# MLA attention: separate query-weight slots for even and odd heads, and a new placement of the query, key and value work over a head's eight steps

A Trainium2 kernel in raw Bass, reviewed for correctness before it was run.

## The reference

~~~python
import math
import jax, jax.numpy as jnp
from jax import lax
import numpy as np
D_MODEL = 1024
BATCH = 1
SEQ = 1024
DEPTH = 2
N_MIXERS = 2
ROPE_THETA = 500000.0
NORM_EPS = 1e-6
Q_BLOCK = 128
MLA_HEADS = 16
MLA_Q_LORA = 384
MLA_KV_LORA = 256
MLA_NOPE = 64
MLA_ROPE = 32
MLA_V = 64
MLA_QK = MLA_NOPE + MLA_ROPE
MLA_DOWN = MLA_Q_LORA + MLA_KV_LORA + MLA_ROPE
DIFF_HEADS = 8
DIFF_HEAD_DIM = 64
DIFF_V = 2 * DIFF_HEAD_DIM
DIFF_ROPE = DIFF_HEAD_DIM // 4
DIFF_QK_WIDTH = DIFF_HEADS * 2 * DIFF_HEAD_DIM
DIFF_V_WIDTH = DIFF_HEADS * DIFF_V
DIFF_QKV = 2 * DIFF_QK_WIDTH + DIFF_V_WIDTH
D_FF = 2816
CONV_WIDTH = 3
N_MLA_LAYERS = (DEPTH + N_MIXERS - 1) // N_MIXERS
N_DIFF_LAYERS = DEPTH // N_MIXERS
kernel_name = 'hybrid_mla_diffattn_convffn_encoder'
def rmsnorm(x, g=None):
    x32 = x.astype(jnp.float32)
    y = x32 * lax.rsqrt(jnp.mean(x32 * x32, axis=-1, keepdims=True) + NORM_EPS)
    if g is not None:
        y = y * g.astype(jnp.float32)
    return y.astype(x.dtype)
def rope_cos_sin(positions, rot_dim):
    inv_freq = ROPE_THETA ** (-jnp.arange(0, rot_dim, 2, dtype=jnp.float32) / rot_dim)
    ang = positions.astype(jnp.float32)[..., None] * inv_freq
    return jnp.cos(ang), jnp.sin(ang)
def apply_rope(x, cos, sin):
    extra = x.ndim - cos.ndim
    shp = cos.shape[:2] + (1,) * extra + cos.shape[-1:]
    c, s = cos.reshape(shp), sin.reshape(shp)
    half = x.shape[-1] // 2
    x32 = x.astype(jnp.float32)
    x1, x2 = x32[..., :half], x32[..., half:]
    return jnp.concatenate([x1 * c - x2 * s, x2 * c + x1 * s], axis=-1).astype(x.dtype)
def to_blocks(t):
    b, s = t.shape[:2]
    t = t.reshape((b, s // Q_BLOCK, Q_BLOCK) + t.shape[2:])
    return jnp.moveaxis(t, 1, 0)
def from_blocks(t):
    t = jnp.moveaxis(t, 0, 1)
    return t.reshape((t.shape[0], t.shape[1] * t.shape[2]) + t.shape[3:])
def mla_mixer(h, cos, sin, w_down, q_norm_g, kv_norm_g, w_uq, w_ukv, w_o):
    b, s, _ = h.shape
    down = h @ w_down
    c_q, c_kv, k_rope = jnp.split(down, [MLA_Q_LORA, MLA_Q_LORA + MLA_KV_LORA], axis=-1)
    q = (rmsnorm(c_q, q_norm_g) @ w_uq).reshape(b, s, MLA_HEADS, MLA_QK)
    q_nope = q[..., :MLA_NOPE]
    q_rope = apply_rope(q[..., MLA_NOPE:], cos, sin)
    kv = (rmsnorm(c_kv, kv_norm_g) @ w_ukv).reshape(b, s, MLA_HEADS, MLA_NOPE + MLA_V)
    k_nope, v = kv[..., :MLA_NOPE], kv[..., MLA_NOPE:]
    k_rope = apply_rope(k_rope, cos, sin)
    scale = MLA_QK ** -0.5
    def block(qb):
        qn, qr = qb
        sc = (jnp.einsum('bqhd,bkhd->bhqk', qn, k_nope)
              + jnp.einsum('bqhr,bkr->bhqk', qr, k_rope))
        p = jax.nn.softmax(sc.astype(jnp.float32) * scale, axis=-1).astype(v.dtype)
        return jnp.einsum('bhqk,bkhd->bqhd', p, v)
    o = from_blocks(lax.map(block, (to_blocks(q_nope), to_blocks(q_rope))))
    return o.reshape(b, s, MLA_HEADS * MLA_V) @ w_o
def diff_mixer(h, cos, sin, layer_idx, w_qkv, lam_q1, lam_k1, lam_q2, lam_k2, w_o):
    b, s, _ = h.shape
    q, k, v = jnp.split(h @ w_qkv, [DIFF_QK_WIDTH, 2 * DIFF_QK_WIDTH], axis=-1)
    q = q.reshape(b, s, DIFF_HEADS, 2, DIFF_HEAD_DIM)
    k = k.reshape(b, s, DIFF_HEADS, 2, DIFF_HEAD_DIM)
    v = v.reshape(b, s, DIFF_HEADS, DIFF_V)
    q = jnp.concatenate([apply_rope(q[..., :DIFF_ROPE], cos, sin), q[..., DIFF_ROPE:]], axis=-1)
    k = jnp.concatenate([apply_rope(k[..., :DIFF_ROPE], cos, sin), k[..., DIFF_ROPE:]], axis=-1)
    lam_init = 0.8 - 0.6 * math.exp(-0.3 * layer_idx)
    f32 = jnp.float32
    lam = (jnp.exp(jnp.sum(lam_q1.astype(f32) * lam_k1.astype(f32)))
           - jnp.exp(jnp.sum(lam_q2.astype(f32) * lam_k2.astype(f32))) + lam_init)
    scale = DIFF_HEAD_DIM ** -0.5
    def block(qb):
        sc = jnp.einsum('bqhcd,bkhcd->bhcqk', qb, k).astype(f32) * scale
        p = jax.nn.softmax(sc, axis=-1)
        a = (p[:, :, 0] - lam * p[:, :, 1]).astype(v.dtype)
        return jnp.einsum('bhqk,bkhe->bqhe', a, v)
    o = from_blocks(lax.map(block, to_blocks(q)))
    o = (rmsnorm(o) * (1.0 - lam_init)).astype(h.dtype)
    return o.reshape(b, s, DIFF_V_WIDTH) @ w_o
def conv_ffn(h, w_up, conv_w, conv_b, w_down):
    u = h @ w_up
    pad = CONV_WIDTH // 2
    u = lax.conv_general_dilated(
        u, conv_w[:, None, :].astype(u.dtype), window_strides=(1,), padding=((pad, pad),),
        dimension_numbers=('NWC', 'WIO', 'NWC'), feature_group_count=2 * D_FF) + conv_b
    g, val = jnp.split(u, 2, axis=-1)
    return (jax.nn.silu(g) * val) @ w_down
def setup_inputs(seed: int = 0) -> dict:
    key = jax.random.key(seed)
    ks = jax.random.split(key, 24)
    f32 = jnp.float32
    def dense(k, lead, fan_in, fan_out):
        return jax.random.normal(k, lead + (fan_in, fan_out), f32) * fan_in ** -0.5
    def gain(k, shape):
        return 1.0 + 0.02 * jax.random.normal(k, shape, f32)
    na, nb = (N_MLA_LAYERS,), (N_DIFF_LAYERS,)
    return {
        'x': jax.random.normal(ks[0], (BATCH, SEQ, D_MODEL), f32),
        'positions': jnp.broadcast_to(jnp.arange(SEQ, dtype=jnp.int32), (BATCH, SEQ)),
        'attn_norm_g': gain(ks[1], (DEPTH, D_MODEL)),
        'ffn_norm_g': gain(ks[2], (DEPTH, D_MODEL)),
        'final_norm_g': gain(ks[3], (D_MODEL,)),
        'mla_w_down': dense(ks[4], na, D_MODEL, MLA_DOWN),
        'mla_q_norm_g': gain(ks[5], na + (MLA_Q_LORA,)),
        'mla_kv_norm_g': gain(ks[6], na + (MLA_KV_LORA,)),
        'mla_w_uq': dense(ks[7], na, MLA_Q_LORA, MLA_HEADS * MLA_QK),
        'mla_w_ukv': dense(ks[8], na, MLA_KV_LORA, MLA_HEADS * (MLA_NOPE + MLA_V)),
        'mla_w_o': dense(ks[9], na, MLA_HEADS * MLA_V, D_MODEL),
        'diff_w_qkv': dense(ks[10], nb, D_MODEL, DIFF_QKV),
        'diff_lam_q1': 0.1 * jax.random.normal(ks[11], nb + (DIFF_HEAD_DIM,), f32),
        'diff_lam_k1': 0.1 * jax.random.normal(ks[12], nb + (DIFF_HEAD_DIM,), f32),
        'diff_lam_q2': 0.1 * jax.random.normal(ks[13], nb + (DIFF_HEAD_DIM,), f32),
        'diff_lam_k2': 0.1 * jax.random.normal(ks[14], nb + (DIFF_HEAD_DIM,), f32),
        'diff_w_o': dense(ks[15], nb, DIFF_V_WIDTH, D_MODEL),
        'ffn_w_up': dense(ks[16], (DEPTH,), D_MODEL, 2 * D_FF),
        'ffn_conv_w': jax.random.normal(ks[17], (DEPTH, CONV_WIDTH, 2 * D_FF), f32) * CONV_WIDTH ** -0.5,
        'ffn_conv_b': 0.02 * jax.random.normal(ks[18], (DEPTH, 2 * D_FF), f32),
        'ffn_w_down': dense(ks[19], (DEPTH,), D_FF, D_MODEL),
    }
def reference(x, positions, attn_norm_g, ffn_norm_g, final_norm_g,
              mla_w_down, mla_q_norm_g, mla_kv_norm_g, mla_w_uq, mla_w_ukv, mla_w_o,
              diff_w_qkv, diff_lam_q1, diff_lam_k1, diff_lam_q2, diff_lam_k2, diff_w_o,
              ffn_w_up, ffn_conv_w, ffn_conv_b, ffn_w_down):
    cos_a, sin_a = rope_cos_sin(positions, MLA_ROPE)
    cos_b, sin_b = rope_cos_sin(positions, DIFF_ROPE)
    for i in range(DEPTH):
        h = rmsnorm(x, attn_norm_g[i])
        j = i // N_MIXERS
        if i % N_MIXERS == 0:
            x = x + mla_mixer(h, cos_a, sin_a, mla_w_down[j], mla_q_norm_g[j], mla_kv_norm_g[j],
                              mla_w_uq[j], mla_w_ukv[j], mla_w_o[j])
        else:
            x = x + diff_mixer(h, cos_b, sin_b, i, diff_w_qkv[j], diff_lam_q1[j], diff_lam_k1[j],
                               diff_lam_q2[j], diff_lam_k2[j], diff_w_o[j])
        x = x + conv_ffn(rmsnorm(x, ffn_norm_g[i]), ffn_w_up[i], ffn_conv_w[i], ffn_conv_b[i],
                         ffn_w_down[i])
    return rmsnorm(x, final_norm_g)
_drawn_inputs = setup_inputs
def setup_inputs(seed=0):
    import zlib
    import numpy as np
    out = dict(_drawn_inputs(seed))
    spreads = {}
    factors = {'final_norm_g': 26.928,
     'mla_q_norm_g': 8.0,
     'mla_kv_norm_g': 8.0,
     'diff_lam_k2': 146.992,
     'ffn_norm_g': 8.0,
     'diff_lam_q1': 14.074,
     'diff_lam_k1': 38.126,
     'diff_lam_q2': 25.392,
     'ffn_conv_b': 8.0,
     'diff_w_qkv': 3.197,
     'diff_w_o': 3.214}
    for name, (base, spread) in spreads.items():
        noise = np.random.default_rng([zlib.crc32(name.encode()), seed]).standard_normal(out[name].shape)
        drawn = base * np.exp(spread * noise) if base else spread * noise
        out[name] = __import__('jax').numpy.asarray(drawn.astype(out[name].dtype))
    for name, factor in factors.items():
        out[name] = (out[name] * factor).astype(out[name].dtype)
    return out
~~~

## The kernel before

This version passed the check below.

Parts that the change does not touch are left out, as marked.

~~~python
import math
from contextlib import ExitStack
import numpy as np
import concourse.bass as bass
from concourse import mybir
F32 = mybir.dt.float32
F32R = mybir.dt.float32r
I32 = mybir.dt.int32
ACT = mybir.ActivationFunctionType
ALU = mybir.AluOpType
AX_X = mybir.AxisListType.X
P = 128
D_MODEL = 1024
SEQ = 1024
HALF = 512
KT = D_MODEL // P
QT = SEQ // P
NORM_EPS = 1e-6
ROPE_THETA = 500000.0
MLA_HEADS, MLA_NOPE, MLA_ROPE, MLA_V = 16, 64, 32, 64
MLA_QK = MLA_NOPE + MLA_ROPE
MLA_Q_LORA, MLA_KV_LORA = 384, 256
CQ, CKV = MLA_Q_LORA // P, MLA_KV_LORA // P
MLA_UNITS = CQ + CKV + 1
MLA_SCALE = MLA_QK ** -0.5
DIFF_HEADS, DIFF_DIM = 8, 64
DIFF_V = 2 * DIFF_DIM
DIFF_ROPE = DIFF_DIM // 4
DIFF_SCALE = DIFF_DIM ** -0.5
DIFF_LAYER = 1
LAM_INIT = 0.8 - 0.6 * math.exp(-0.3 * DIFF_LAYER)
D_FF = 2816
FT = D_FF // P
GROUPS = FT // 2
V_ATTN_G, V_FFN_G, V_FINAL_G = 0, 2 * KT, 4 * KT
V_CQ_G = 5 * KT
V_CKV_G = V_CQ_G + CQ
V_CONV_W = V_CKV_G + CKV
V_CONV_B = V_CONV_W + 2 * 3 * 2 * FT
V_COLS = V_CONV_B + 2 * 2 * FT
KB = 1024
HX_AT = 28928
HX_HI_AT, HX_LO_AT = HX_AT, HX_AT + 56 * KB
X_IN_AT = HX_LO_AT + 56 * KB
RAW_AT = X_IN_AT + 32 * KB
SUMS_AT = RAW_AT + 8 * KB
LOCAL_HI_AT = SUMS_AT + 6 * KB
LOCAL_LO_AT = LOCAL_HI_AT + 6 * KB
PARTS_AT = LOCAL_LO_AT + 6 * KB
CONV_AT = PARTS_AT + 6 * KB
WARM_AT = CONV_AT + 8 * KB
X_OUT_AT = HX_AT + 64 * KB
LATENT_AT = 155392
LATENT_STAT_AT = LATENT_AT + 20 * KB
VALUE_HI_AT = 179968
VALUE_LO_AT = VALUE_HI_AT + 8 * KB
THIRD_RAW_AT = X_IN_AT - 4 * KB
THIRD_HI_AT = WARM_AT + 512
C_IDENT, C_PAIR, C_ROPE = 0, P, 2 * P
C_COLS = C_ROPE + 4
_TWO_PI = 2.0 * math.pi
# ... lines 62 to 68 left out
PI_SAFE = 3.1415925
# ... lines 70 to 280 left out
def project_phase(nc, tag, x, hh, hl, w_dram, cst, ones, attn_dram, outputs, x_dram, spill_dram, nm, out_norm, slots,
                  ahead):
    with ExitStack() as c:
        def sb(name, shape, dt):
            return c.enter_context(nc.sbuf_tensor(tag + name, shape, dt))
        def sem(name):
            return nc.alloc_semaphore(name=tag + name)
# ... lines 288 to 293 left out
        acc = [c.enter_context(nc.psum_tensor(f"{tag}acc{s}", [P, SEQ], F32)) for s in range(2)]
# ... lines 295 to 301 left out
        total = c.enter_context(nc.psum_tensor(tag + "total", [P, SEQ], F32))
# ... lines 303 to 305 left out
        if normed:
            scaled = [nc.alloc_sbuf_tensor_at(f"{tag}scaled{i}", [P, SEQ], F32, offset=RAW_AT + 4 * SEQ * i)
                      for i in range(3)]
            rstd = c.enter_context(nc.psum_tensor(tag + "rstd", [P, SEQ], F32))
# ... lines 310 to 448 left out
PAIRS = FT
# ... lines 450 to 461 left out
FIRST_BLOCKS = ("S4", "S2", "S1", "A11", "A12")
PRODUCT_OF = {"A11": "P1", "A12": "P2", "S4": "P3", "A22": "P4", "S1": "P5", "S2": "P6", "S3": "P7"}
class UpBlocks:
    def __init__(self, nc, layer, spaces):
        def at(name, shape, dt, offset):
            return nc.alloc_sbuf_tensor_at(f"up{layer}_{name}", shape, dt, offset=offset)
        def sem(name):
            return nc.alloc_semaphore(name=f"up{layer}_{name}")
# ... lines 470 to 528 left out
def ffn_phase(nc, layer, x, x_out, x_dram, y_dram, up_dram, down_dram, vecs, cst, ones, nm, out_norm, blocks, spaces, ahead):
    tag = f"ffn{layer}_"
    with ExitStack() as c:
        def at(name, shape, dt, offset):
            return nc.alloc_sbuf_tensor_at(tag + name, shape, dt, offset=offset)
        def sem(name):
            return nc.alloc_semaphore(name=tag + name)
# ... lines 536 to 541 left out
        ps = c.enter_context(nc.psum_tensor(tag + "ps", [P, 8 * HALF], F32))
        def bank(i):
            return ps[:, i * HALF:(i + 1) * HALF]
        BANK_A, BANK_C = (0, 2), (1, 3)
        BANK_D, BANK_F, BANK_B, BANK_E = range(4, 8)
        DOWN_BANKS = (0, 1, 6, 7, 2, 3, 4, 5)
# ... lines 548 to 550 left out
        ADDS, NACC = 2 * KT, 8
# ... lines 552 to 585 left out
        T_STEPS = [(t, q) for t in (T1, T2, T3, T4) for q in range(2)]
# ... lines 587 to 619 left out
        def _(sp):
# ... lines 621 to 636 left out
            for s in range(2):
                sp.wait_ge(up[s].hi_done, 1)
                sp.wait_ge(up[s].lo_done, 1)
            load_raw(2, 0)
            def cycle(p, par, m):
# ... lines 642 to 647 left out
                elif not (isinstance(p, int) and p == PAIRS - 2):
                    sp.wait_ge(lo_done, block_no(p, "A22"))
                    load_raw(p + 2, par)
                store_y(p - 1)
# ... lines 652 to 658 left out
            cycle(PAIRS - 1, 1, PAIRS // 2)
            sp.wait_ge(lo_done, block_no(PAIRS - 2, "A22"))
            load_down(1, 1)
            sp.wait_ge(prod, product_no(PAIRS - 1, "P6"))
# ... lines 663 to 679 left out
        def _(act):
            def free(p, name):
                if isinstance(p, int) and p == 1:
                    return 3 if name in ("A11", "A12") else 0
# ... lines 684 to 780 left out
        def _(pool):
            def t_low(t):
                for q in range(2):
                    pool.wait_ge(t_hi, T_STEPS.index((t, q)) + 1)
                    pool.tensor_tensor(t_part(b_lo, t, q), t_raw(t, q), t_part(b_hi, t, q).bitcast(F32),
                                       ALU.subtract).then_inc(t_lo_pool, 1)
# ... lines 787 to 790 left out
            def cycle(p, par, m):
                pool.wait_ge(lo_done, block_no(p, "S2"))
                pool.tensor_tensor(block_raw(par, "S3"), block_raw(par, "A11"), block_raw(par, "A21"),
                                   ALU.subtract).then_inc(summed, 1)
                block_low(pool, blocks, p, par, "S3")
                if not is_last(p):
                    pool.wait_ge(lo_done, block_no(p, "S3"))
                    add_sums(pool, blocks, p + 1, 1 - par, 32 * m)
                    block_low(pool, blocks, p + 1, 1 - par, "A11")
# ... lines 800 to 831 left out
        def _(dve):
# ... lines 833 to 837 left out
            def t_low(t):
                for q in range(2):
                    dve.wait_ge(t_hi, T_STEPS.index((t, q)) + 1)
                    dve.tensor_tensor(t_part(b_lo, t, q), t_raw(t, q), t_part(b_hi, t, q).bitcast(F32),
                                      ALU.subtract).then_inc(t_lo_dve, 1)
# ... lines 843 to 905 left out
        def _(pe):
            def passes(out, hi, lo, x_hi, x_lo, start, stop):
                pe.matmul(out, hi, x_hi, start=start, stop=False, skip_group_check=True)
                pe.matmul(out, hi, x_lo, start=False, stop=False, skip_group_check=True)
                return pe.matmul(out, lo, x_hi, start=False, stop=stop, skip_group_check=True)
            def product(p, name, b, t, start=True, stop=True):
                pe.wait_ge(hi_done, block_no(p, name))
                pe.wait_ge(lo_done, block_no(p, name))
                for k in range(4):
                    mm = passes(bank(b), w_hi[name][:, k, :], w_lo[name][:, k, :], b_hi[:, t, k, :], b_lo[:, t, k, :],
# ... lines 916 to 988 left out
class Latent:
    def __init__(self, sb):
# ... lines 991 to 993 left out
        self.key_lo = [sb(f"lat_key_lo{b}", [P, SEQ], F32R) for b in range(2)]
def scale_latent(small, raw, vecs, lat, first, gain_col, psum_rstd):
    tiles = [raw[:, first + k, :] for k in range(small.n)]
    small.scale_in(lambda k: tiles[k], lambda k: vecs[:, gain_col + k:gain_col + k + 1],
                   by_half(lat.c_hi, first), by_half(lat.c_lo, first), tiles, [psum_rstd])
def mla_down_phase(nc, x, hh, hl, down_dram, x_dram, pos_dram, table_dram, vecs, cst, ones, lat, table,
                   raw, acc, nkv, value, slots, ahead):
    tag = "mdn_"
    with ExitStack() as c:
        def sb(name, shape, dt):
            return c.enter_context(nc.sbuf_tensor(tag + name, shape, dt))
        def sem(name):
            return nc.alloc_semaphore(name=tag + name)
        def psum(name, cols):
            return c.enter_context(nc.psum_tensor(tag + name, [P, cols], F32))
# ... lines 1009 to 1018 left out
        nm.sum_in(lambda k: x[:, k, :], [raw[:, 0, :], raw[:, 1, :]], raw[:, 2, :], total_cols,
                  x_ready=lambda e, k: e.wait_ge(x_loaded[k], 16))
        nq = Norm(sem, "qn", CQ, MLA_Q_LORA, stat[1])
        nq.sum_in(lambda k: raw[:, k, :], [space[0], space[1]], space[4], spare[:, 0:QT])
# ... lines 1023 to 1026 left out
        nm.scale_in(lambda k: x[:, k, :], lambda k: vecs[:, V_ATTN_G + k:V_ATTN_G + k + 1],
                    by_half(hh), by_half(hl),
                    [raw[:, 2, :], raw[:, 3, :], raw[:, 4, :], table[:]], [rstd[:]],
                    x_ready=lambda e, k: e.wait_ge(x_loaded[k], 16))
        block = c.enter_context(nc.Block())
        @block.sync
        def _(sp):
# ... lines 1034 to 1037 left out
            norm_done(sp, nm)
            sp.dma_start(r.pos, pos_dram.partition_broadcast(P)).then_inc(pos_loaded, 16)
            for m in range(2, MLA_UNITS):
                load_weight(sp, slots[m % 2], m // 2, down_dram[m])
                if m == 3:
                    value.load(sp)
            ahead.load(sp, (slots[0], slots[0]))
            sp.wait_ge(r.table_done, 5)
            for i in range(2):
                sp.dma_start(table_dram[i], tables[i]).then_inc(tables_stored, 16)
            sp.wait_ge(tables_stored, 32)
        @block.scalar
        def _(act):
# ... lines 1051 to 1055 left out
            for m in range(MLA_UNITS - 1):
                act.wait_ge(slots[m % 2].used, m // 2 + 1)
                act.activation(raw[:, m, :], acc[m % 2][:], ACT.Copy).then_inc(unit_taken, 1)
                if m + 2 < MLA_UNITS:
                    split_high(act, slots[m % 2], m // 2 + 1)
# ... lines 1061 to 1127 left out
class ValueWeights:
    def __init__(self, nc, source):
        def sem(name):
            return nc.alloc_semaphore(name="values_" + name)
# ... lines 1132 to 1135 left out
        self.loaded, self.hi_done, self.lo_done = sem("loaded"), sem("hi_done"), sem("lo_done")
    def load(self, sp):
        sp.dma_start(self.raw[:], self.source).then_inc(self.loaded, 16)
    def split_high(self, act):
        act.wait_ge(self.loaded, 16)
        act.activation(self.hi[:], self.raw[:], ACT.Copy).then_inc(self.hi_done, 1)
    def split_low(self, pool):
        pool.wait_ge(self.hi_done, 1)
        pool.tensor_tensor(self.lo[:], self.raw[:], self.hi[:].bitcast(F32), ALU.subtract).then_inc(self.lo_done, 1)
def mla_attention_phase(nc, lat, table, q_dram, key_dram, cst, outputs, s_ps, nkv, value, wq, wk, proj_ready, ahead):
    tag = "mat_"
    LAG_T, LAG_V = 2, 5
    HT = QT
    Q_SLOTS, V_SLOTS, K_SLOTS, ODD_KEY_SLOT, Q_SPLIT, K_SPLIT = (0, 2), (2, 4), (5, 6), 1, 3, 6
    VALUE_UNITS = 2 * QT
    with ExitStack() as c:
        def sb(name, shape, dt):
            return c.enter_context(nc.sbuf_tensor(tag + name, shape, dt))
        def sem(name):
            return nc.alloc_semaphore(name=tag + name)
        def psum(name, cols):
            return c.enter_context(nc.psum_tensor(tag + name, [P, cols], F32))
# ... lines 1158 to 1187 left out
        value_banks = [turn_ps[0], turn_ps[1], o_ps]
        def use_q(h, parity, half):
            return 3 * h + parity + half
        def use_k(h, half):
# ... lines 1192 to 1205 left out
            head(MLA_HEADS - 1, 1, False, True)
        def pair_of(h, parity):
            return (h - parity) // 2
        block = c.enter_context(nc.Block())
        @block.sync
        def _(sp):
            def load(w, n, source):
                load_weight(sp, w, n, source[bass.ds(n, 1)].rearrange("a p k m -> (a p) k m"))
            load(wq, 1, q_dram)
            with sp.Fori(1, MLA_HEADS // 2) as i:
                load(wq, 2 * i, q_dram)
                load(wk, i, key_dram)
                load(wq, 2 * i + 1, q_dram)
            sp.wait_ge(wk.hi_done, MLA_HEADS // 2)
            sp.wait_ge(wk.lo_done, MLA_HEADS // 2)
            ahead.load(sp, (wq, None))
        @block.scalar
        def _(act):
            def take_q(h, parity, half):
                act.wait_ge(proj_taken, use_q(h, parity, half) + 1)
                act.activation(q_hi[parity][:, half * HALF:(half + 1) * HALF], q32[:], ACT.Copy) \
                   .then_inc(q_hi_done, 1)
            def take_k(h, half):
                cols = slice(half * HALF, (half + 1) * HALF)
                act.wait_ge(proj_ready, use_k(h, half) + 1)
                act.activation(lat.key_hi[0][0:64, cols], proj_ps[0:64, :], ACT.Copy)
                need(act, odd_key_lo, h // 2)
                act.activation(k32[0:64, cols], proj_ps[64:P, :], ACT.Copy).then_inc(proj_act, 1)
            def take_odd_key(h):
                need(act, scores_ready, HT * h)
                act.wait_ge(proj_act, h + 2)
                act.activation(lat.key_hi[1][0:64, :], k32[0:64, :], ACT.Copy).then_inc(odd_key_hi, 1)
            def take_v(h, parity):
                need(act, o_ready, 4 * h - 4)
# ... lines 1240 to 1249 left out
            def take_o(p):
                act.wait_ge(o_ready, p + 1)
                act.activation(o_part[0:64, :], o_ps[64:P, 0:2 * P], ACT.Copy).then_inc(o_part_done, 1)
            def head(h, parity, first, last):
                for t in range(HT):
                    n = HT * h + t
                    slot(h, parity, t, n, first, scores=True, more=not last)
            def slot(h, parity, t, n, first, scores, more):
# ... lines 1258 to 1261 left out
                    act.wait_ge(shift_ready, n + 1)
                    need(act, turned, 2 * n - 6)
                    act.activation(probs[t % 4][:], s_ps[t % 2][:], ACT.Exp, bias=shift[:, col:col + 1],
                                   scale=MLA_SCALE, accum_out=row_sum[:, col:col + 1]).then_inc(exp_done, 1)
                if t % 2 == 1 and not (first and t < LAG_V):
                    take_o(4 * h + (t - LAG_V) // 2)
                if scores and more and t in Q_SLOTS:
                    take_q(h + 1, 1 - parity, Q_SLOTS.index(t))
                if scores and parity == 0 and t == ODD_KEY_SLOT:
                    take_odd_key(h)
                if scores and parity == 0 and t in V_SLOTS:
                    b = V_SLOTS.index(t)
                    take_v(h + b, b)
                if scores and more and parity == 1 and t in K_SLOTS:
                    take_k(h + 1, K_SLOTS.index(t))
                if scores and more and t in (Q_SPLIT, K_SPLIT):
                    split_next(h, parity, t)
                if scores and not more and t == 7:
                    ahead.split_high(act, (wq,))
            def split_next(h, parity, t):
                if isinstance(h, int) and h + 2 >= MLA_HEADS:
                    return
                if t == Q_SPLIT:
                    split_high(act, wq, h + 2, use_q(h + 1, 1 - parity, 1) + 1)
                elif parity == 0:
                    split_high(act, wk, h // 2 + 1, use_k(h, 1) + 1)
            def values_out(j):
                act.wait_ge(values_ready, j + 1)
                act.activation(*value_tiles(j), ACT.Copy).then_inc(values_act, 1)
            def shared_key_high():
                act.wait_ge(key_summed, 1)
                for b in range(2):
                    act.activation(lat.key_hi[b][64:P, :], s_ps[1][64:P, :], ACT.Copy).then_inc(key_hi, 1)
            for k in range(CKV):
                norm_high(act, nkv, k, 0)
            take_q(0, 0, 0)
            for k in range(CKV):
                norm_high(act, nkv, k, 1)
            for j in (0, 2):
                values_out(j)
            take_q(0, 0, 1)
            values_out(4)
            split_high(act, wq, 1, use_q(0, 0, 1) + 1)
            shared_key_high()
            values_out(6)
            take_k(0, 0)
            for j in (8, 10):
                values_out(j)
            take_k(0, 1)
# ... lines 1311 to 1316 left out
        def _(pool):
            def low_q(h, parity, half):
                cols = slice(half * HALF, (half + 1) * HALF)
                pool.wait_ge(q_hi_done, 2 * h + (half + 1))
                pool.tensor_tensor(q_lo[parity][:, cols], q32[:], q_hi[parity][:, cols].bitcast(F32),
                                   ALU.subtract).then_inc(q_lo_done, 1)
            def head(h, parity, first, last):
                for t in range(HT):
# ... lines 1325 to 1327 left out
                    if not (first and t == 0):
                        pool.wait_ge(passed_on, n)
                    pool.tensor_tensor(passed[:], inv_sum[:, col:col + 1], inv_sum[:, col:col + 1],
                                       ALU.mult).then_inc(passed_on, 1)
                    pool.tensor_scalar(probs[t % 4][:], probs[t % 4][:], inv_sum[:, col:col + 1], 1.0,
                                       ALU.mult, ALU.mult).then_inc(probs_scaled, 1)
                    if not last and t in Q_SLOTS:
                        low_q(h + 1, 1 - parity, Q_SLOTS.index(t))
                    if parity == 0 and t == ODD_KEY_SLOT:
                        low_odd_key(h)
                    if parity == 0 and t in V_SLOTS:
                        b = V_SLOTS.index(t)
                        low_v(h + b, b)
                    if not (isinstance(h, int) and h + 2 >= MLA_HEADS):
                        if t == Q_SPLIT:
                            split_low(pool, wq, h + 2)
                        if t == K_SPLIT and parity == 0:
                            split_low(pool, wk, h // 2 + 1)
            def low_odd_key(h):
                pool.wait_ge(odd_key_hi, h // 2 + 1)
                pool.tensor_tensor(lat.key_lo[1][0:64, :], k32[0:64, :], lat.key_hi[1][0:64, :].bitcast(F32),
                                   ALU.subtract).then_inc(odd_key_lo, 1)
# ... lines 1350 to 1353 left out
            norm_low(pool, nkv, 0, 0, nkv.lo_even)
            norm_low(pool, nkv, 0, 1, nkv.lo_even)
            low_q(0, 0, 0)
            for b in range(2):
                pool.memset(v[b][:, :, 0:MLA_V].bitcast(F32), 0.0).then_inc(v_zero, 1)
            low_q(0, 0, 1)
            split_low(pool, wq, 1)
            pairs(pool, head)
            ahead.split_low(pool)
        @block.vector
        def _(dve):
            def take_q(h, parity, half):
                dve.wait_ge(proj_ready, use_q(h, parity, half) + 1)
                need(dve, q_lo_done, 2 * h + half)
                dve.tensor_tensor(q32[:], proj_ps[:], table[:, half * HALF:(half + 1) * HALF],
                                  ALU.mult).then_inc(proj_taken, 1)
            def take_k(h, half):
                cols = slice(half * HALF, (half + 1) * HALF)
                dve.wait_ge(proj_act, h + (half + 1))
                dve.tensor_tensor(lat.key_lo[0][0:64, cols], proj_ps[0:64, :],
                                  lat.key_hi[0][0:64, cols].bitcast(F32), ALU.subtract) \
                   .then_inc(proj_taken, 1)
            def slot(h, parity, t, n, first, scores, more):
                if scores:
# ... lines 1378 to 1388 left out
                if not (first and t < LAG_T) and (scores or t < LAG_T):
                    m, tm = n - LAG_T, (t - LAG_T) % HT
                    b = (tm // 2) % 2
                    for half in range(2):
                        dve.wait_ge(pt_hi_done, 2 * m + (half + 1))
                        part = (slice(None), slice(4 * half, 4 * half + 4), slice((tm % 2) * P, (tm % 2 + 1) * P))
                        dve.tensor_tensor(pt_lo[b][part], turn_ps[half][:].rearrange("p (k m) -> p k m", m=P),
                                          pt_hi[b][part].bitcast(F32), ALU.subtract).then_inc(pt_lo_done, 1)
                if t % 2 == 1 and not (first and t < LAG_V):
                    p = 4 * h + (t - LAG_V) // 2
# ... lines 1399 to 1402 left out
                    if parity == 0 and t == LAG_V:
                        dve.wait_ge(v_hi_done, h + 2)
                        dve.wait_ge(v_lo_done, h + 2)
                    out = flat(outputs[:, bass.ds(tile, 1), q0:q0 + 2 * P])
                    dve.tensor_tensor(out[rows:rows + 64, :], o_ps[0:64, 0:2 * P],
                                      o_part[0:64, :], ALU.add).then_inc(o_added, 1)
                if scores and more and t in Q_SLOTS:
                    take_q(h + 1, 1 - parity, Q_SLOTS.index(t))
                if scores and more and parity == 1 and t in K_SLOTS:
                    take_k(h + 1, K_SLOTS.index(t))
            def head(h, parity, first, last):
                for t in range(HT):
                    slot(h, parity, t, HT * h + t, first, True, not last)
            def values_out(j):
                dve.wait_ge(values_ready, j + 1)
                dve.tensor_copy(*value_tiles(j)).then_inc(values_dve, 1)
            def shared_key_low():
                for b in range(2):
                    dve.wait_ge(key_hi, 2)
                    dve.tensor_tensor(lat.key_lo[b][64:P, :], s_ps[1][64:P, :],
                                      lat.key_hi[b][64:P, :].bitcast(F32), ALU.subtract).then_inc(key_lo, 1)
            for k in range(CKV):
                norm_scale(dve, nkv, k, 0)
# ... lines 1426 to 1429 left out
            norm_low(dve, nkv, 1, 1, nkv.lo_odd)
            dve.tensor_tensor(k32[:], s_ps[1][:], table[:], ALU.mult).then_inc(key_turned, 1)
            for j in (1, 3):
                values_out(j)
# ... lines 1434 to 1442 left out
                values_out(j)
            pairs(dve, head)
            for t in range(LAG_V - 1):
                slot(MLA_HEADS, 0, t, HT * MLA_HEADS + t, False, False, False)
        @block.tensor
        def _(pe):
            def project(w, content, k0, kn, half, free):
                cols = slice(half * HALF, (half + 1) * HALF)
                wait_weight(pe, w, content)
                need(pe, proj_taken, free)
                for k in range(kn):
                    mm = three_passes(pe, proj_ps[:], w.hi[:, k, :], w.lo[:, k, :], lat.c_hi[:, k0 + k, cols],
                                      lat.c_lo[:, k0 + k, cols], k == 0, k == kn - 1)
                mm.then_inc(proj_ready, 1)
            def give_q(h, parity, half):
                project(wq, h, 0, CQ, half, use_q(h, parity, half))
            def give_k(h, half):
                project(wk, h // 2, CQ, CKV, half, use_k(h, half))
            def slot(h, parity, t, n, first, scores, more):
                if scores:
                    q0 = t * P
                    if t == 0:
                        if parity == 0:
                            pe.wait_ge(proj_taken, use_k(h, 1) + 1)
                        else:
                            pe.wait_ge(odd_key_lo, (h + 1) // 2)
# ... lines 1469 to 1503 left out
                    for k in range(QT):
                        pe.matmul(o_ps[:, 0:2 * P], vh[:, k, MLA_V:3 * MLA_V], pt_hi[b][:, k, :],
                                  start=(k == 0), stop=False)
                        mm = pe.matmul(o_ps[:, 0:2 * P], vh[:, k, 0:2 * MLA_V], pt_lo[b][:, k, :],
                                       start=False, stop=(k == QT - 1))
                    mm.then_inc(o_ready, 1)
                if scores and more and t in Q_SLOTS:
                    give_q(h + 1, 1 - parity, Q_SLOTS.index(t))
                if scores and more and parity == 1 and t in K_SLOTS:
                    give_k(h + 1, K_SLOTS.index(t))
            def head(h, parity, first, last):
                for t in range(HT):
                    slot(h, parity, t, HT * h + t, first, True, not last)
            def value_unit(j):
                key = (j // 2) * P
                cols = slice(HALF * (j % 2), HALF * (j % 2) + HALF)
                if j == 0:
                    pe.wait_ge(value.hi_done, 1)
                    pe.wait_ge(value.lo_done, 1)
                if j % QT == 0:
                    for k in range(CKV):
                        norm_wait(pe, nkv, k, j // QT)
                if j >= 3:
                    pe.wait_ge(values_dve if (j - 3) % 2 else values_act, (j - 3) // 2 + 1)
# ... lines 1528 to 1559 left out
def latent_attention(nc, space, weight_spaces, x_dram, pos_dram, down_dram, q_dram, key_dram, value_dram, table_dram,
                     vecs, cst, ones, ahead):
    def sem(name):
        return nc.alloc_semaphore(name=name)
    slots = [WeightSlot(sem, f"mdn_w{i}", weight_spaces[i], total=MLA_UNITS // 2) for i in range(2)]
    proj_ready = sem("mat_proj_ready")
    wq = WeightSlot(sem, "mat_wq", [part[:, 0:CQ, :] for part in weight_spaces[0]], proj_ready,
                    lambda n: 3 * n, total=MLA_HEADS)
    wk = WeightSlot(sem, "mat_wk", [part[:, CQ:CQ + CKV, :] for part in weight_spaces[0]], proj_ready)
    value = ValueWeights(nc, value_dram)
    with ExitStack() as c:
        def sb(name, shape, dt):
            return c.enter_context(nc.sbuf_tensor(name, shape, dt))
        lat = Latent(sb)
        table = sb("lat_table", [P, SEQ], F32)
        stat = nc.alloc_sbuf_tensor_at("lat_stat", [P, QT], F32, offset=LATENT_STAT_AT + 64)
        s_ps = [c.enter_context(nc.psum_tensor(f"lat_s{i}", [P, SEQ], F32)) for i in range(2)]
        nkv = Norm(sem, "kvn", CKV, MLA_KV_LORA, stat)
        with nc.sbuf_tensor("mdn_hh", [P, KT, SEQ], F32R) as hh, nc.sbuf_tensor("mdn_hl", [P, KT, SEQ], F32R) as hl:
            raw = nc.alloc_sbuf_tensor_at("mdn_raw", [P, CQ + CKV, SEQ], F32, offset=LATENT_AT)
            mla_down_phase(nc, space, hh, hl, down_dram, x_dram, pos_dram, table_dram, vecs, cst, ones, lat, table,
                           raw, s_ps, nkv, value, slots, Ahead([wq, wk], [q_dram[0], key_dram[0]]))
        mla_attention_phase(nc, lat, table, q_dram, key_dram, cst, space, s_ps, nkv, value, wq, wk,
                            proj_ready, ahead)
def diff_attention_phase(nc, x, hh, hl, w_dram, table_dram, lam_dram, x_dram, attn_dram, vecs, cst, ones, nm, o_norm, slots,
                         proj_ready, ahead):
    tag = "dif_"
    LAG_V = 5
    HT = QT
    with ExitStack() as c:
        def sb(name, shape, dt):
            return c.enter_context(nc.sbuf_tensor(tag + name, shape, dt))
        def sem(name):
            return nc.alloc_semaphore(name=tag + name)
        def psum(name, cols):
            return c.enter_context(nc.psum_tensor(tag + name, [P, cols], F32))
# ... lines 1596 to 1638 left out
        SECOND = (K1, Q1, V1)
# ... lines 1640 to 1650 left out
        FIRST_BANK = {K0: 0, Q0: 1, K1: 2, V0: 3, V1: 4}
        LAST_BANK = {Q1: 3, V0: 4, V1: 5}
        ROT = {K0: 0, K1: 1, Q0: 2, Q1: 3}
# ... lines 1654 to 1657 left out
        SWAP_HALVES = [i ^ (DIFF_ROPE // 2) for i in range(32)]
# ... lines 1659 to 1666 left out
        def every_slot(eng, slot):
            def head(h, parity, first, last):
                for t in range(HT):
                    slot(h, parity, t, HT * h + t, first, True, not last)
# ... lines 1671 to 1677 left out
        def _(sp):
            def load(w, n, h, part):
                load_weight(sp, w, n, w_dram[bass.ds(3 * h + part, 1)].rearrange("a p k m -> (a p) k m"))
            def store(h):
                sp.wait_ge(o_taken, 4 * h + 4)
                sp.dma_start(attn_dram[bass.ds(h, 1)].rearrange("a p t -> (a p) t"), o_out[:]) \
                  .then_inc(o_stored, 16)
            sp.dma_start(first_v.raw, w_dram[2]).then_inc(first_v.loaded, 16)
            for i in range(2):
                sp.dma_start((cosine, sine)[i][:], table_dram[i]).then_inc(tables_loaded, 16)
# ... lines 1688 to 1709 left out
        def _(act):
            def take(h, use, scale=1.0):
                act.wait_ge(proj_ready, bank(h, use) + 1)
                if use in ROT:
                    if not (isinstance(h, int) and h == 0):
# ... lines 1715 to 1717 left out
                else:
                    out = v32[:, 0:HALF] if use == V0 else v32[:, HALF:SEQ]
                act.activation(out, proj_ps[:], ACT.Copy, scale=scale).then_inc(proj_taken, 1)
            def take_turned_v(h, use):
                act.wait_ge(proj_ready, bank(h, use) + 1)
                need(act, o_ready, 4 * h)
                tiles = slice(4 * (use - TURN0), 4 * (use - TURN0) + 4)
# ... lines 1725 to 1737 left out
            def square_head(h):
                act.wait_ge(o_taken, 4 * h)
                act.activation(o_sq[:], o_out[:], ACT.Square).then_inc(o_norm.sq_ready, 1)
            def slot(h, parity, t, n, first, scores, more):
                if scores:
                    for m in range(2):
# ... lines 1744 to 1748 left out
                        act.activation((p0, p1)[m][t % 2][:], s_ps[m][:], ACT.Exp,
                                       bias=neg_max[:, col:col + 1], accum_out=total).then_inc(exp_done, 1)
                        if m == 0 and t == 3:
                            take_turned_v(h, TURN0)
# ... lines 1753 to 1825 left out
        def _(pool):
            def by_cosine(h, use):
                pool.wait_ge(proj_taken, bank(h, use) + 1)
                need(pool, rotated_ready, turn_no(h, use) - 1)
                half = slice(HALF, SEQ) if use in SECOND else slice(0, HALF)
                pool.tensor_tensor(by_cos[:], plain[ROT[use]][:], cosine[:, half], ALU.mult).then_inc(cos_done, 1)
            def low_q(h, use):
                pool.wait_ge(rot_hi, turn_no(h, use))
                cols = slice(HALF, SEQ) if use == Q1 else slice(0, HALF)
                for m in range(2):
                    rows = slice(64 * m, 64 * m + 64)
                    for z in range(2):
# ... lines 1838 to 1840 left out
                        pool.wait_ge(q_lo_done, 8 * h + (4 * (use == Q1) + 2 * m + z + 1))
            def slot(h, parity, t, n, first, scores, more):
                if not scores:
                    return
# ... lines 1845 to 1872 left out
        def _(dve):
            def shuffle(h, use):
                dve.wait_ge(proj_taken, bank(h, use) + 1)
                if use in (K0, K1):
                    need(dve, k_lo_done, 2 * h - (1 if use == K0 else 0))
# ... lines 1878 to 1898 left out
            def low_v(h, use):
                dve.wait_ge(v_hi_done, 2 * h + (use - TURN0 + 1))
                tiles = slice(4 * (use - TURN0), 4 * (use - TURN0) + 4)
                dve.tensor_tensor(v_lo[:, tiles, :], proj_ps[:].rearrange("p (k m) -> p k m", m=P),
                                  v_hi[:, tiles, :].bitcast(F32), ALU.subtract).then_inc(proj_taken, 1)
            def take_sums(h, parity):
                cols = slice(HT * parity, HT * parity + HT)
# ... lines 1906 to 1910 left out
                dve.scalar_tensor_tensor(o_norm.stat[:, bass.ds(QT * h - QT, QT)], o_sum, 1.0 / o_norm.width,
                                         eps_row[:], ALU.mult, ALU.add).then_inc(sums_taken, 1)
            def slot(h, parity, t, n, first, scores, more):
                if t == LAG_V and not first:
                    take_sums(h, 1 - parity)
# ... lines 1916 to 1939 left out
                if turn:
                    for half in range(2):
                        dve.wait_ge(pt_hi_done, 2 * n + (half - 1))
                        part = (slice(None), slice(4 * half, 4 * half + 4), slice((tm % 2) * P, (tm % 2 + 1) * P))
                        dve.tensor_tensor(pt_lo[(tm // 2) % 2][part], turn_ps[half][:].rearrange("p (k m) -> p k m", m=P),
                                          pt_hi[(tm // 2) % 2][part].bitcast(F32), ALU.subtract).then_inc(pt_lo_done, 1)
                if not scores:
                    return
# ... lines 1948 to 1976 left out
        def _(pe):
            def project(h, use, w, content):
                half = use in SECOND
                cols = slice(half * HALF, (half + 1) * HALF)
                wait_weight(pe, w, content)
                need(pe, proj_taken, bank(h, use))
                for k in range(KT):
                    if isinstance(h, int) and h == 0 and use in (K0, K1):
                        norm_wait(pe, nm, k, int(half))
                    mm = three_passes(pe, proj_ps[:], w.hi[:, k, :], w.lo[:, k, :], hh[:, k, cols],
                                      hl[:, k, cols], k == 0, k == KT - 1)
                mm.then_inc(proj_ready, 1)
            def turn_v(h, use):
                pe.wait_ge(proj_taken, bank(h, use))
# ... lines 1991 to 2068 left out
def final_norm_phase(nc, x, out_dram, vecs, cst, nm):
    tag = "fin_"
    with ExitStack() as c:
        staging = nc.alloc_sbuf_tensor_at(tag + "staging", [P, KT, SEQ], F32, offset=X_IN_AT)
        rstd = c.enter_context(nc.psum_tensor(tag + "rstd", [P, SEQ], F32))
        stored = nc.alloc_semaphore(name=tag + "stored")
# ... lines 2075 to 2090 left out
def encoder_trunk(nc, x, pos, vecs_in, consts_in, mla_down, mla_q, mla_keys, mla_values, mla_o, up0, down0, diff_qkv,
                  lam, diff_o, up1, down1, out):
    diff_dram = nc.dram_tensor("diff_outputs", (KT, P, SEQ), F32, kind="Internal").ap()
    x_spill = nc.dram_tensor("x_spill", (P, KT, SEQ), F32, kind="Internal").ap()
    y_dram = nc.dram_tensor("ffn_products", (FT, P, SEQ), F32, kind="Internal").ap()
    table_dram = nc.dram_tensor("rope_tables", (2, P, SEQ), F32, kind="Internal").ap()
    with ExitStack() as c:
        def sb(name, shape, dt):
            return c.enter_context(nc.sbuf_tensor(name, shape, dt))
        vecs, cst, ones = sb("vecs", [P, V_COLS], F32), sb("cst", [P, C_COLS], F32), sb("ones", [P, 1], F32)
        loaded = c.enter_context(nc.semaphore("small_loaded"))
        ones_set = c.enter_context(nc.semaphore("ones_set"))
# ... lines 2103 to 2113 left out
        def slots(tag, totals, used=None, counts=(lambda n: n, lambda n: n)):
            return [WeightSlot(lambda n: nc.alloc_semaphore(name=n), f"{tag}_w{i}", spaces[i], used, counts[i],
# ... lines 2116 to 2118 left out
        heads_space = heads_scope.enter_context(nc.sbuf_tensor("heads", [P, KT, SEQ], F32, side="right"))
# ... lines 2120 to 2122 left out
        def norm(name, width=D_MODEL, per_tile=False):
            stat = sb(name + "_stat", [P, QT * KT if per_tile else QT], F32)
            return Norm(lambda n: nc.alloc_semaphore(name=n), name, KT, width, stat, per_tile)
# ... lines 2126 to 2130 left out
        qkv_done = nc.alloc_semaphore(name="diff_proj_ready")
# ... lines 2132 to 2141 left out
        with nc.sbuf_tensor("x_first", [P, KT, SEQ], F32) as x_first:
# ... lines 2143 to 2206 left out
def kernel(**inputs):
# ... lines 2208 to 2225 left out
    for name, a in laid_out.items():
        arrays["in_" + name] = np.ascontiguousarray(a)
        args.append(nc.dram_tensor("in_" + name, a.shape, mybir.dt.from_np(a.dtype), kind="ExternalInput").ap())
    out = nc.dram_tensor("out", (P, KT, SEQ), F32, kind="ExternalOutput").ap()
# ... lines 2230 to 2233 left out
~~~

## The change

The query weights get two slots, one per head parity, so that the weights of a later head can be loaded and split while the current ones are still being multiplied. The query projection of an odd head is cut into two-tile and one-tile parts over steps 0, 2, 4 and 6 of the even head. The even head's query projection stays at steps 0 and 2 of the odd head, with the key projections at steps 4 and 6. Value copies and weight splits move to less loaded steps, so that TensorE, ScalarE and GpSimd see an even load.

~~~diff
--- before.py
+++ after.py
@@ -1040,9 +1040,9 @@
             for m in range(2, MLA_UNITS):
                 load_weight(sp, slots[m % 2], m // 2, down_dram[m])
                 if m == 3:
                     value.load(sp)
-            ahead.load(sp, (slots[0], slots[0]))
+            ahead.load(sp, [slots[0]] * 3)
             sp.wait_ge(r.table_done, 5)
             for i in range(2):
                 sp.dma_start(table_dram[i], tables[i]).then_inc(tables_stored, 16)
             sp.wait_ge(tables_stored, 32)
@@ -1145,9 +1145,11 @@
 def mla_attention_phase(nc, lat, table, q_dram, key_dram, cst, outputs, s_ps, nkv, value, wq, wk, proj_ready, ahead):
     tag = "mat_"
     LAG_T, LAG_V = 2, 5
     HT = QT
-    Q_SLOTS, V_SLOTS, K_SLOTS, ODD_KEY_SLOT, Q_SPLIT, K_SPLIT = (0, 2), (2, 4), (5, 6), 1, 3, 6
+    Q_PARTS = ({0: (0, 0, 2), 2: (0, 2, 3), 4: (1, 0, 2), 6: (1, 2, 3)}, {0: (0, 0, 3), 2: (1, 0, 3)})
+    Q_SLOTS = ((2, 6), (0, 2))
+    V_SLOTS, K_SLOTS, ODD_KEY_SLOT, Q_SPLIT, K_SPLIT = (0, 4), (4, 6), 1, 3, 5
     VALUE_UNITS = 2 * QT
     with ExitStack() as c:
         def sb(name, shape, dt):
             return c.enter_context(nc.sbuf_tensor(tag + name, shape, dt))
@@ -1208,18 +1210,18 @@
             return (h - parity) // 2
         block = c.enter_context(nc.Block())
         @block.sync
         def _(sp):
-            def load(w, n, source):
-                load_weight(sp, w, n, source[bass.ds(n, 1)].rearrange("a p k m -> (a p) k m"))
-            load(wq, 1, q_dram)
+            def load(w, n, source, tile):
+                load_weight(sp, w, n, source[bass.ds(tile, 1)].rearrange("a p k m -> (a p) k m"))
             with sp.Fori(1, MLA_HEADS // 2) as i:
-                load(wq, 2 * i, q_dram)
-                load(wk, i, key_dram)
-                load(wq, 2 * i + 1, q_dram)
-            sp.wait_ge(wk.hi_done, MLA_HEADS // 2)
-            sp.wait_ge(wk.lo_done, MLA_HEADS // 2)
-            ahead.load(sp, (wq, None))
+                load(wq[0], i, q_dram, 2 * i)
+                load(wk, i, key_dram, i)
+                load(wq[1], i, q_dram, 2 * i + 1)
+            for w in (wk, wq[1]):
+                sp.wait_ge(w.hi_done, MLA_HEADS // 2)
+                sp.wait_ge(w.lo_done, MLA_HEADS // 2)
+            ahead.load(sp, (wq[0], None))
         @block.scalar
         def _(act):
             def take_q(h, parity, half):
                 act.wait_ge(proj_taken, use_q(h, parity, half) + 1)
@@ -1264,10 +1266,10 @@
                     act.activation(probs[t % 4][:], s_ps[t % 2][:], ACT.Exp, bias=shift[:, col:col + 1],
                                    scale=MLA_SCALE, accum_out=row_sum[:, col:col + 1]).then_inc(exp_done, 1)
                 if t % 2 == 1 and not (first and t < LAG_V):
                     take_o(4 * h + (t - LAG_V) // 2)
-                if scores and more and t in Q_SLOTS:
-                    take_q(h + 1, 1 - parity, Q_SLOTS.index(t))
+                if scores and more and t in Q_SLOTS[parity]:
+                    take_q(h + 1, 1 - parity, Q_SLOTS[parity].index(t))
                 if scores and parity == 0 and t == ODD_KEY_SLOT:
                     take_odd_key(h)
                 if scores and parity == 0 and t in V_SLOTS:
                     b = V_SLOTS.index(t)
@@ -1276,14 +1278,14 @@
                     take_k(h + 1, K_SLOTS.index(t))
                 if scores and more and t in (Q_SPLIT, K_SPLIT):
                     split_next(h, parity, t)
                 if scores and not more and t == 7:
-                    ahead.split_high(act, (wq,))
+                    ahead.split_high(act, (wq[0],))
             def split_next(h, parity, t):
                 if isinstance(h, int) and h + 2 >= MLA_HEADS:
                     return
                 if t == Q_SPLIT:
-                    split_high(act, wq, h + 2, use_q(h + 1, 1 - parity, 1) + 1)
+                    split_high(act, wq[parity], (h - parity) // 2 + 1, use_q(h, parity, 1) + 1)
                 elif parity == 0:
                     split_high(act, wk, h // 2 + 1, use_k(h, 1) + 1)
             def values_out(j):
                 act.wait_ge(values_ready, j + 1)
@@ -1300,9 +1302,8 @@
             for j in (0, 2):
                 values_out(j)
             take_q(0, 0, 1)
             values_out(4)
-            split_high(act, wq, 1, use_q(0, 0, 1) + 1)
             shared_key_high()
             values_out(6)
             take_k(0, 0)
             for j in (8, 10):
@@ -1330,18 +1331,18 @@
                     pool.tensor_tensor(passed[:], inv_sum[:, col:col + 1], inv_sum[:, col:col + 1],
                                        ALU.mult).then_inc(passed_on, 1)
                     pool.tensor_scalar(probs[t % 4][:], probs[t % 4][:], inv_sum[:, col:col + 1], 1.0,
                                        ALU.mult, ALU.mult).then_inc(probs_scaled, 1)
-                    if not last and t in Q_SLOTS:
-                        low_q(h + 1, 1 - parity, Q_SLOTS.index(t))
+                    if not last and t in Q_SLOTS[parity]:
+                        low_q(h + 1, 1 - parity, Q_SLOTS[parity].index(t))
                     if parity == 0 and t == ODD_KEY_SLOT:
                         low_odd_key(h)
                     if parity == 0 and t in V_SLOTS:
                         b = V_SLOTS.index(t)
                         low_v(h + b, b)
                     if not (isinstance(h, int) and h + 2 >= MLA_HEADS):
                         if t == Q_SPLIT:
-                            split_low(pool, wq, h + 2)
+                            split_low(pool, wq[parity], (h - parity) // 2 + 1)
                         if t == K_SPLIT and parity == 0:
                             split_low(pool, wk, h // 2 + 1)
             def low_odd_key(h):
                 pool.wait_ge(odd_key_hi, h // 2 + 1)
@@ -1356,9 +1357,8 @@
             low_q(0, 0, 0)
             for b in range(2):
                 pool.memset(v[b][:, :, 0:MLA_V].bitcast(F32), 0.0).then_inc(v_zero, 1)
             low_q(0, 0, 1)
-            split_low(pool, wq, 1)
             pairs(pool, head)
             ahead.split_low(pool)
         @block.vector
         def _(dve):
@@ -1405,10 +1405,10 @@
                         dve.wait_ge(v_lo_done, h + 2)
                     out = flat(outputs[:, bass.ds(tile, 1), q0:q0 + 2 * P])
                     dve.tensor_tensor(out[rows:rows + 64, :], o_ps[0:64, 0:2 * P],
                                       o_part[0:64, :], ALU.add).then_inc(o_added, 1)
-                if scores and more and t in Q_SLOTS:
-                    take_q(h + 1, 1 - parity, Q_SLOTS.index(t))
+                if scores and more and t in Q_SLOTS[parity]:
+                    take_q(h + 1, 1 - parity, Q_SLOTS[parity].index(t))
                 if scores and more and parity == 1 and t in K_SLOTS:
                     take_k(h + 1, K_SLOTS.index(t))
             def head(h, parity, first, last):
                 for t in range(HT):
@@ -1445,18 +1445,21 @@
             for t in range(LAG_V - 1):
                 slot(MLA_HEADS, 0, t, HT * MLA_HEADS + t, False, False, False)
         @block.tensor
         def _(pe):
-            def project(w, content, k0, kn, half, free):
+            def project(w, content, base, total, half, free, first=0, end=None):
                 cols = slice(half * HALF, (half + 1) * HALF)
-                wait_weight(pe, w, content)
-                need(pe, proj_taken, free)
-                for k in range(kn):
-                    mm = three_passes(pe, proj_ps[:], w.hi[:, k, :], w.lo[:, k, :], lat.c_hi[:, k0 + k, cols],
-                                      lat.c_lo[:, k0 + k, cols], k == 0, k == kn - 1)
-                mm.then_inc(proj_ready, 1)
-            def give_q(h, parity, half):
-                project(wq, h, 0, CQ, half, use_q(h, parity, half))
+                end = total if end is None else end
+                if first == 0:
+                    wait_weight(pe, w, content)
+                    need(pe, proj_taken, free)
+                for k in range(first, end):
+                    mm = three_passes(pe, proj_ps[:], w.hi[:, k, :], w.lo[:, k, :], lat.c_hi[:, base + k, cols],
+                                      lat.c_lo[:, base + k, cols], k == 0, k == total - 1)
+                if end == total:
+                    mm.then_inc(proj_ready, 1)
+            def give_q(h, parity, half, first=0, end=CQ):
+                project(wq[parity], (h - parity) // 2, 0, CQ, half, use_q(h, parity, half), first, end)
             def give_k(h, half):
                 project(wk, h // 2, CQ, CKV, half, use_k(h, half))
             def slot(h, parity, t, n, first, scores, more):
                 if scores:
@@ -1506,10 +1509,10 @@
                                   start=(k == 0), stop=False)
                         mm = pe.matmul(o_ps[:, 0:2 * P], vh[:, k, 0:2 * MLA_V], pt_lo[b][:, k, :],
                                        start=False, stop=(k == QT - 1))
                     mm.then_inc(o_ready, 1)
-                if scores and more and t in Q_SLOTS:
-                    give_q(h + 1, 1 - parity, Q_SLOTS.index(t))
+                if scores and more and t in Q_PARTS[parity]:
+                    give_q(h + 1, 1 - parity, *Q_PARTS[parity][t])
                 if scores and more and parity == 1 and t in K_SLOTS:
                     give_k(h + 1, K_SLOTS.index(t))
             def head(h, parity, first, last):
                 for t in range(HT):
@@ -1562,10 +1565,10 @@
     def sem(name):
         return nc.alloc_semaphore(name=name)
     slots = [WeightSlot(sem, f"mdn_w{i}", weight_spaces[i], total=MLA_UNITS // 2) for i in range(2)]
     proj_ready = sem("mat_proj_ready")
-    wq = WeightSlot(sem, "mat_wq", [part[:, 0:CQ, :] for part in weight_spaces[0]], proj_ready,
-                    lambda n: 3 * n, total=MLA_HEADS)
+    wq = [WeightSlot(sem, f"mat_wq{b}", [part[:, first:first + CQ, :] for part in weight_spaces[0]], proj_ready,
+                     lambda n: 6 * n, total=MLA_HEADS // 2) for b, first in ((0, 0), (1, CQ + CKV))]
     wk = WeightSlot(sem, "mat_wk", [part[:, CQ:CQ + CKV, :] for part in weight_spaces[0]], proj_ready)
     value = ValueWeights(nc, value_dram)
     with ExitStack() as c:
         def sb(name, shape, dt):
@@ -1577,9 +1580,9 @@
         nkv = Norm(sem, "kvn", CKV, MLA_KV_LORA, stat)
         with nc.sbuf_tensor("mdn_hh", [P, KT, SEQ], F32R) as hh, nc.sbuf_tensor("mdn_hl", [P, KT, SEQ], F32R) as hl:
             raw = nc.alloc_sbuf_tensor_at("mdn_raw", [P, CQ + CKV, SEQ], F32, offset=LATENT_AT)
             mla_down_phase(nc, space, hh, hl, down_dram, x_dram, pos_dram, table_dram, vecs, cst, ones, lat, table,
-                           raw, s_ps, nkv, value, slots, Ahead([wq, wk], [q_dram[0], key_dram[0]]))
+                           raw, s_ps, nkv, value, slots, Ahead([wq[0], wk, wq[1]], [q_dram[0], key_dram[0], q_dram[1]]))
         mla_attention_phase(nc, lat, table, q_dram, key_dram, cst, space, s_ps, nkv, value, wq, wk,
                             proj_ready, ahead)
 def diff_attention_phase(nc, x, hh, hl, w_dram, table_dram, lam_dram, x_dram, attn_dram, vecs, cst, ones, nm, o_norm, slots,
                          proj_ready, ahead):
~~~

## The check

The check is the build for the chip, then a run in the instruction-level simulator with its race detector on. The run must end, and the outputs must be finite and agree with the reference within bounds. The ways it can end:

A. it passes
B. a data race: two accesses to the same memory (SBUF, PSUM or DRAM) that nothing orders, a PSUM bank conflict among them
C. a semaphore race: a wait that different increments can meet, or an increment or clear that is not ordered with a wait and can change what the wait sees
D. deadlock or hang: instructions wait on each other for ever, whether the build finds the cycle, the simulator stops, or the run times out
E. NaN or inf turns up in an output or on the way
F. wrong values: finite, but they differ from the reference by more than the check allows
G. a read of memory that was never written or still holds another tile's data, or an access out of bounds
H. the build refuses the kernel: no space, an operand or instruction that the hardware rules do not allow, or a check of the builder such as low-precision accumulation
I. the chip stops the program with an error

## The review, before the run

**Weight space.** `wq[0]`, `wk` and `wq[1]` take tiles 0:3, 3:5 and 5:8 (`first:first + CQ` with `first = CQ + CKV = 5`). They are disjoint and end at KT = 8. Tiles 5:8 belonged to `slots[0]`. `ahead.load(sp, [slots[0]] * 3)` gives all three loads the same predecessor, whose total of 3 matches units 0, 2 and 4.

**Split counts.**
- `wq[0]`: content 0 comes from the preload, contents 1..7 from heads 0, 2, ..., 12 at step 3.
- `wq[1]`: content 0 comes from the preload, contents 1..7 from heads 1, 3, ..., 13.
- `wk`: contents 1..7 come from even heads at step 5.
- The guard `h + 2 >= MLA_HEADS` drops heads 14 and 15 on both ScalarE and GpSimd.

Each slot reaches 8, which is what SP's final waits and `total=MLA_HEADS // 2` need. The removed `split_high(act, wq, 1, ...)`, `split_low(pool, wq, 1)` and `load(wq, 1, q_dram)` go together.

**Reuse of hi and lo.** At step 3 ScalarE waits for `use_q(h, parity, 1) + 1`. This is the last reader of that slot: 3h+2 for even h and 3h+3 for odd h. The other parity's projection is using the other slot. For `wk`, `use_k(h, 1) + 1` was met before head h began. At the end, `6 * 8 = 48` equals 32 query plus 16 key projections, so the next phase overwrites space 0 only after all of them. SP also waits for `wk` and `wq[1]` to be split before it reloads raw.

**SP order.** In trip i, the `wq[0]` load needs content i-1, which for i ≥ 2 is split at head 2(i-2), step 3. `wk` follows at step 5 and `wq[1]` in the next head at step 3. The order is monotone, and each load can be issued before the split that wants it. No cycle appears.

**The cut accumulation.** Even-head parts are (0,0,2), (0,2,3), (1,0,2), (1,2,3). Start is only at k=0, stop only at k=2, and `proj_ready` rises only when `end == total`. The takers run at `Q_SLOTS[0] = (2, 6)`, exactly where the parts end. `proj_ps` is one bank; the scores (4 banks), the two turn banks and `o_ps` fill the other seven, so their start flags do not clear its bits. The Trainium skill's PSUM page confines a start's clearing to its own bank. The next start waits on `need(pe, proj_taken, free)`: 3h+4 at step 0 and 3h+5 at step 4, the latter met by VectorE at step 2.

**Projection order.** It stays q even, k even, q odd, so `use_q` and `use_k` still number it. For h=0 this gives 0,1,2,3, then 4,5. `give_k` passes base=CQ and total=CKV, which indexes the same latent tiles.

**q32 and q_hi.** `need(dve, q_lo_done, 2 * h + half)` still covers the single q32. An odd head's second half is split at step 6 and is wanted by scores only from step 4 of the next head. A wait for both halves at step 0 would not cycle either.

**Keys.** Writing `key_hi[0]` at step 4 of an odd head follows the even head's scores. `need(act, odd_key_lo, h // 2)` protects `k32`.

**Values.** The first copy moves to step 0. `need(act, o_ready, 4 * h - 4)` is the last use of that buffer, reached at step 3 of the previous head. In head 0 the `shift_ready` wait puts the copy behind VectorE's `values_out` work. VectorE still waits for `v_hi_done` and `v_lo_done` of h+2 before overwriting the pair's tile.

**Numerics.** The sums run in the same order, so values should be unchanged.

**Least trusted place.** The preload's `split_high` call in `mla_down_phase` is not shown and is unchanged. If it paired slots with predecessors, `wq[1]` would never be split and the kernel would hang. The attention phase passes `(wq[0],)` to `split_high` beside a two-entry `load`, which suggests that the tuple only names waits. Three more semaphores are a small risk against the 256 on the core, of which some are reserved.

Chances: A 83%, B 3%, C 2%, D 5%, E 1%, F 2%, G 1%, H 3%, I 0%.
Forecast: A.

## The result

The version failed with a data race.

~~~text
RaceCondition: Single-core race (core 0)
READ(heads) without proper synchronization with prior op WRITE(heads) which is Activation instruction #78, but this READ is only synchronized with Activation instructions through #77.
Prior Instruction I-966 : ACT Activation wait:S[mat_values_ready]>=15 out=[dt.float32@heads_set+896:[[8192, 128], [1024, 4], [1, 128]]] in=[dt.float32@mat_o_set:[[512, 128], [1, 512]], 0, 1, 0] func=ActivationFunctionType.Copy  update:S[mat_values_act]++1
Current Instruction I-969 : ACT Activation out=[dt.float32r@mat_v0_set+64:[[1536, 128], [192, 8], [1, 64]]] in=[dt.float32@heads_set:[[8192, 128], [128, 8], [1, 64]], 0, 1, 0] func=ActivationFunctionType.Copy  update:S[mat_v_hi_done]++1
~~~

## The repair

A later version passed the same check. Against the failing version:

~~~diff
--- before.py
+++ after.py
@@ -1233,18 +1233,20 @@
                 act.activation(lat.key_hi[0][0:64, cols], proj_ps[0:64, :], ACT.Copy)
                 need(act, odd_key_lo, h // 2)
                 act.activation(k32[0:64, cols], proj_ps[64:P, :], ACT.Copy).then_inc(proj_act, 1)
             def take_odd_key(h):
                 need(act, scores_ready, HT * h)
                 act.wait_ge(proj_act, h + 2)
                 act.activation(lat.key_hi[1][0:64, :], k32[0:64, :], ACT.Copy).then_inc(odd_key_hi, 1)
             def take_v(h, parity):
                 need(act, o_ready, 4 * h - 4)
+                if isinstance(h, int) and h == 0:
+                    act.wait_ge(values_act, QT)
                 act.activation(v[parity][:, :, MLA_V:2 * MLA_V], head_values(h, parity), ACT.Copy).then_inc(v_hi_done, 1)
             def turn_back(n, t, pair):
                 pt = pt_hi[(t // 2) % 2]
                 if t % 2 == 0:
                     need(act, o_ready, pair - 1)
                 for half in range(2):
                     act.wait_ge(turned, 2 * n + (half + 1))
                     act.activation(pt[:, 4 * half:4 * half + 4, (t % 2) * P:(t % 2 + 1) * P],
                                    turn_ps[half][:].rearrange("p (k m) -> p k m", m=P),
~~~

## Why

**The fault.** The change moves the first value copy of each even head from step 2 to step 0: `V_SLOTS` goes from `(2, 4)` to `(0, 4)`. In head 0, `take_v(0, 0)` reads the values that the prologue has just written into `heads`. At step 0 nothing says that the last of those writes has completed.

**Who writes what is read.** ScalarE takes the even value units, and the visible VectorE calls in the prologue take odd ones. In `value_unit`, an even j covers the first 512 value columns (`HALF * (j % 2)`), which are heads 0 to 7. So ScalarE itself wrote the tile that head 0 reads.

The message agrees. The prior instruction waits for `S[mat_values_ready]>=15`; since `values_out` waits for `j + 1`, this is j = 14. It writes `heads` at offset 896, four tiles 1024 apart, 128 columns each. The current instruction reads eight blocks of 64 columns, 128 apart, from offset 0. Its last block is 896 to 959, inside that write.

**What order there was.** Both instructions are on ScalarE, and the detector did not accept program order as completion. `take_v` had only `need(act, o_ready, 4 * h - 4)`, which asks for a negative count at h = 0. The Exp of the same step waits for `shift_ready`. That can carry back only what its producers had waited for.

In `value_unit`, TensorE waits for `(j - 3) // 2 + 1` of `values_act` or `values_dve`, by the parity of j - 3. The last unit, j = 15, asks for 12 // 2 + 1 = 7 of `values_act`. That covers j = 0, 2, ..., 12. The eighth increment belongs to j = 14, and among these waits only one at j = 17 would ask for it; `VALUE_UNITS` is 16. This fits a message that names j = 14 as the one write missing. That #77 is the copy of j = 12 is not counted out.

**Why step 2 passed before.** The earlier version passed with the copy at step 2. There the visible code puts `take_q(1, 1, 1)` in front of it. Its wait on `proj_taken` leads through VectorE to TensorE's projection at the end of step 2. By then TensorE may have waited for the eighth copy before reusing a value bank. The lines that would show this are left out, so the exact route is not settled. The change also moves odd-head query takes to steps 2 and 6, so step 0 has no such wait either.

**The repair.** It adds two lines to `take_v`: `if isinstance(h, int) and h == 0:` and `act.wait_ge(values_act, QT)`. `QT` is 8, and ScalarE increments `values_act` once for each of j = 0, 2, ..., 14, which is eight times. The wait can therefore be met only when all eight copies have completed. It cannot hang on ScalarE's own stream, because all eight copies precede it in code order.

This is a cure and not a silencing: it waits for the completion of the very write that is read. The `isinstance` guard limits it to the first copy. The copy for head 1 comes later on the same engine and stands behind the same wait. Later heads had no wait added, and the repaired version passed.

The second query slot, the preload of three, the cut accumulation and the moved splits are untouched by the repair. Neither the message nor the repair points at them. Putting the first copy back at step 2 while keeping the rest is not run.

## On a chip

Harm is possible but not shown. The Trainium skill's VectorE page reports a measured stale read on trn2 between consecutive instructions of one engine without a semaphore, including a ScalarE accumulator output used as the next instruction's scale. Here step 0's Exp and its wait stand between the two in code order, so a stale read may be rare or absent; nothing shown measures this case.

## The review in hindsight

The step that fell short is: "In head 0 the `shift_ready` wait puts the copy behind VectorE's `values_out` work." It singled out the right move, the first copy to step 0, and the right head, but looked at the wrong producer. It took VectorE as the engine whose writes mattered and said nothing of ScalarE's own.

Printed code showed otherwise. `cols = slice(HALF * (j % 2), ...)` gives the first 512 value columns to even j, and ScalarE's prologue calls `values_out` for 0, 2, 4, 6, 8, 10. Head 0's values are therefore ScalarE's own output, which ScalarE then reads.

The next question was which wait covers the eighth `values_act`. `pe.wait_ge(values_dve if (j - 3) % 2 else values_act, (j - 3) // 2 + 1)` reaches only 7 at j = 15. `take_v`, as far as it was printed, waits on no value semaphore. That pointed to j = 14 as the one copy that needed another wait before step 0. Left-out lines could still have held one, so the doubt could be raised but not fully closed.

The review gave B 3%. Its least trusted place was the preload's `split_high`, which the failure and the repair do not touch.

## What to carry to other kernels

When an instruction is moved earlier, list each buffer it reads, find the engine that wrote those exact bytes, and name the wait that covers the last write at the new place. Off TensorE, program order on one engine is not such a wait: the race detector refused it here, and the Trainium skill's VectorE page reports measured stale reads of that kind. Count ring waits to the end, since a wait that guards reuse of a bank may never ask for the last increments.
